# A change to a kernel

A Trainium2 kernel in raw Bass. Each change is traced through the code before it is run; then its result is given, and at the end why.

## The inputs

From the reference program:

~~~python
D_MODEL = 1024
BATCH = 1
SEQ = 512
DEPTH = 1
HEAD_DIM = 64
HEADS_PER_GROUP = 4
DILATION_GROUPS = ((128, 1), (512, 4), (2048, 16))
N_GROUPS = len(DILATION_GROUPS)
N_ATTN_HEADS = N_GROUPS * HEADS_PER_GROUP
ATTN_WIDTH = N_ATTN_HEADS * HEAD_DIM
ATTN_OUT_WIDTH = HEADS_PER_GROUP * HEAD_DIM
QUERY_BLOCK = 128
CONV_WIDTH = D_MODEL // 2
CONV_KERNEL = 31
N_BRANCHES = 2
SPLIT_POINTS = (ATTN_WIDTH, 2 * ATTN_WIDTH, 3 * ATTN_WIDTH, 3 * ATTN_WIDTH + 2 * CONV_WIDTH)
IN_COLS = 3 * ATTN_WIDTH + 2 * CONV_WIDTH + N_BRANCHES * D_MODEL
N_BUCKETS = 32
MAX_DISTANCE = 2048
N_EXPERTS = 16
N_EXPERT_GROUPS = 4
EXPERTS_PER_GROUP = N_EXPERTS // N_EXPERT_GROUPS
TOP_K = 2
D_FF_EXPERT = D_MODEL
MOE_BLOCK = 128
ALPHA = (2 * DEPTH) ** 0.25
BETA = (8 * DEPTH) ** -0.25
LN_EPS = 1e-5
kernel_name = "hybrid_dilated_attn_conformer_grouped_moe_deepnorm"
_drawn_inputs = setup_inputs
def setup_inputs(seed: int = 0) -> dict:
    key = jax.random.key(seed)
    ks = jax.random.split(key, 18)
    f32 = jnp.float32
    def nrm(k, shape, fan_in, scale=1.0):
        return jax.random.normal(k, shape, f32) * (scale * fan_in ** -0.5)
    def gain(k, shape):
        return 1.0 + 0.02 * jax.random.normal(k, shape, f32)
    def small(k, shape):
        return 0.02 * jax.random.normal(k, shape, f32)
    x = jax.random.normal(ks[0], (BATCH, SEQ, D_MODEL), f32)
    w_in = nrm(ks[1], (DEPTH, D_MODEL, IN_COLS), D_MODEL)
    w_in = w_in.at[..., 2 * ATTN_WIDTH:3 * ATTN_WIDTH].multiply(BETA)
    return {
        "x": x,
        "w_in": w_in,
        "w_attn_out": nrm(ks[2], (DEPTH, ATTN_OUT_WIDTH, D_MODEL), ATTN_OUT_WIDTH),
        "w_conv_out": nrm(ks[3], (DEPTH, CONV_WIDTH, D_MODEL), CONV_WIDTH),
        "w_o": nrm(ks[4], (DEPTH, D_MODEL, D_MODEL), D_MODEL, BETA),
        "conv_w": nrm(ks[5], (DEPTH, CONV_KERNEL, CONV_WIDTH), CONV_KERNEL),
        "conv_b": small(ks[6], (DEPTH, CONV_WIDTH)),
        "conv_ln_g": gain(ks[7], (DEPTH, CONV_WIDTH)),
        "conv_ln_b": small(ks[8], (DEPTH, CONV_WIDTH)),
        "ln_mix_g": gain(ks[9], (DEPTH, D_MODEL)),
        "ln_mix_b": small(ks[10], (DEPTH, D_MODEL)),
        "expert_w_gate_up": nrm(ks[11], (DEPTH, N_EXPERTS, D_MODEL, 2 * D_FF_EXPERT), D_MODEL, BETA),
        "expert_w_down": nrm(ks[12], (DEPTH, N_EXPERTS, D_FF_EXPERT, D_MODEL), D_FF_EXPERT, BETA),
        "ln_ffn_g": gain(ks[13], (DEPTH, D_MODEL)),
        "ln_ffn_b": small(ks[14], (DEPTH, D_MODEL)),
        "router_w": nrm(ks[15], (D_MODEL, N_EXPERTS), D_MODEL),
        "rel_bias": 0.5 * jax.random.normal(ks[16], (N_BUCKETS, N_ATTN_HEADS), f32),
    }
def setup_inputs(seed=0):
    import zlib
    import numpy as np
    out = dict(_drawn_inputs(seed))
    spreads = {}
    factors = {'conv_b': 6.404,
     'conv_ln_g': 25.363,
     'conv_ln_b': 64.631,
     'ln_ffn_g': 20.876,
     'ln_ffn_b': 21.752,
     'rel_bias': 20.761,
     'ln_mix_b': 2.702,
     'w_attn_out': 3.86}
    for name, (base, spread) in spreads.items():
        noise = np.random.default_rng([zlib.crc32(name.encode()), seed]).standard_normal(out[name].shape)
        drawn = base * np.exp(spread * noise) if base else spread * noise
        out[name] = __import__('jax').numpy.asarray(drawn.astype(out[name].dtype))
    for name, factor in factors.items():
        out[name] = (out[name] * factor).astype(out[name].dtype)
    return out
~~~

## The kernel

This version passes the check below. Parts that the changes do not touch are left out, as marked.

~~~python
from contextlib import ExitStack
import math
import numpy as np
import concourse.bass as bass
from concourse import mybir
F32 = mybir.dt.float32
F32R = mybir.dt.float32r
I32 = mybir.dt.int32
ALU = mybir.AluOpType
ACT = mybir.ActivationFunctionType
AX = mybir.AxisListType
P = 128
D = 1024
S = 512
NT = S // P
# ... lines 16 to 20 left out
GW = HPG * HD
# ... lines 22 to 27 left out
NE = 16
# ... lines 29 to 34 left out
CH = 2048
CC = CH // KT
RM, HM = 3, 2
RE = 16
AHEAD = 2
GU, DN = 8, 4
TAB = 32
MAXOV = TAB - 1 - NE
HALF = P // 2
STRIP = 32
STACK = 32 + HPG
FRONT = KT // 2
SHARE = (2, 3, 1, 1, 1, 4, 2, 6, 1, 3, 3, 3, 3, 3, 2, 2)
WIDE = 7
BY_PLACE = (0, 1, WIDE, 5, 9, 10, 11, 12, 13, 6, 14, 15, 2, 3, 4, 8)
FIXED = NE - 1
SECOND = TAB - 1
SKIP = 8 * S
STEPS = [(i, half) for i in range(FIXED) for half in ((None,) if SHARE[i] <= 3 else (0, 1))]
EXTRA = len(STEPS) - FIXED
# ... lines 55 to 65 left out
    i, half = STEPS[j]
# ... lines 67 to 74 left out
    gate, down, at = [], [], 0
    for j, (i, half) in enumerate(STEPS):
# ... lines 77 to 82 left out
GATE_AT, DOWN_AT, STATIC = chunk_places()
SPLIT = {GATE_AT[j] + c for j, (_, half) in enumerate(STEPS) if half is not None for c in range(gates(half))}
# ... lines 85 to 88 left out
    for half in range(2):
# ... lines 90 to 125 left out
    plan, at = {}, 0
# ... lines 127 to 138 left out
def build(nc, x, w_in, w_attn_out, w_conv_out, w_o, conv_w, conv_b, conv_ln_g, conv_ln_b,
# ... lines 140 to 142 left out
    with ctx:
        base = (nc.sbuf_base + 63) // 64 * 64
        KB = 1024
        def at(name, shape, dt, kb):
            return nc.alloc_sbuf_tensor_at(name, shape, dt, offset=base + int(kb * KB)).ap()
        def sem(name):
            return ctx.enter_context(nc.semaphore(name))
# ... lines 150 to 178 left out
        RAW_KB = (184.5, 160, 168.5, 176.5, 152, 40, 48, 32, 56, 72, 64, 80, 0, 8, 16, 24)
        raw_e = [at(f"raw_e{s}", [P, CH], F32, RAW_KB[s]) for s in range(RE)]
        raw_0 = at("raw_0", [P, CH], F32, 112)
        raw_1 = [at(f"raw_1{k}", [P, D], F32, (120, 148)[k]) for k in range(2)]
        xe = [at(f"xe{s}", [P, D], F32, (104, 108)[s]) for s in range(2)]
        xe2 = at("xe2", [HALF, D], F32, 112)
# ... lines 185 to 190 stand in the diff
        x1T = [at("x1T0", [P, D], F32, 128), at("x1T1", [P, D], F32, 132)]
        strip = at("strip", [P, 3, 512], F32, 136)
        hT = [at(f"hT{s}", [P, 3, 4, 2, STRIP], F32, (142, 130)[s]) for s in range(2)]
        gate_diag = at("gate_diag", [P, 2, NT, P], F32, 112)
        xt_strip = [at(f"xt_strip{s}", [P, KT * (3, 6)[s] * STRIP], F32, (145, 124)[s]) for s in range(2)]
        yt = [at(f"yt{t}", [P, 2, D], F32, (0, 8, 16, 24)[t]) for t in range(NT)]
# ... lines 197 to 199 left out
        def tiny(name, shape, dt=F32):
            n = int(np.prod(shape[1:])) * 4
            t = at(name, shape, dt, small[0])
            small[0] += (n + 31) // 32 * 32 / KB
            return t
# ... lines 205 to 207 left out
        iota = tiny("iota", [P, P])
# ... lines 209 to 211 left out
        cst = tiny("cst", [P, 112])
# ... lines 213 to 233 left out
        gwt = tiny("gwt", [P, 2, NT])
# ... lines 235 to 238 left out
        lshift = tiny("lshift", [P, NE])
        nmr = tiny("nmr", [P, NT, 1])
        warm = tiny("warm", [P, 1])
        ex = tiny("ex", [P, 8, NE])
# ... lines 243 to 257 stand in the diff
        pairs_r = at("pairs_r", [STACK, 2, P], F32R, 110)
        mxT = at("mxT", [HPG, S], F32, 118)
        assert base + small[0] * KB <= nc.sbuf_usable_end, small
        ps = ctx.enter_context(nc.psum_tensor("ps", [P, 8, S], F32)).ap()
        grow = nc.dram_tensor("grow", [HPG, NG, GTW], F32).ap()
# ... lines 263 to 269 stand in the diff
        M_USES = [len(range(SHARED[s], NM, RM)) if s in SHARED else 0 for s in range(RE)]
        front_in, front_hi, front_lo = sem("front_in"), sem("front_hi"), sem("front_lo")
        hi_ready, lo_ready = sem("hi_ready"), sem("lo_ready")
        chunk_used = sem("chunk_used")
# ... lines 274 to 280 stand in the diff
        mix_split = sem("mix_split")
        proj_done, proj_evac, pair_used = sem("proj_done"), sem("proj_evac"), sem("pair_used")
        glu_sig, glu_done = sem("glu_sig"), sem("glu_done")
        conv_op = sem("conv_op")
        att_s, s_add, s_max, att_exp, r_den, att_p = (sem(n) for n in
                                                      ("att_s", "s_add", "s_max", "att_exp", "r_den", "att_p"))
        att_t, pt_evac, att_o, o_evac = sem("att_t"), sem("pt_evac"), sem("att_o"), sem("o_evac")
        ln_den, lse_ready, lse_T, mixv, mix_exp, mix_F, mixc, aT_sum, aT_hi, aT_ready = (
            sem(n) for n in ("ln_den", "lse_ready", "lse_T", "mixv", "mix_exp", "mix_F", "mixc", "aT_sum", "aT_hi",
                             "aT_ready"))
        cT_done, cstat, cnorm, cb_T, c_silu, c_hi, c_ready = (
            sem(n) for n in ("cT_done", "cstat", "cnorm", "cb_T", "c_silu", "c_hi", "c_ready"))
        sig1, sig0 = sem("sig1"), sem("sig0")
        mcv, mga, merged_sum, m_hi, m_ready = (sem(n) for n in ("mcv", "mga", "merged_sum", "m_hi", "m_ready"))
        xr_in, wo_done, wo_used, lnv, x1_ready = (
            sem(n) for n in ("xr_in", "wo_done", "wo_used", "lnv", "x1_ready"))
        x1_T, x1T_sb, logits, rv, r_exp, sel_ready, rank_mm, tables = (
            sem(n) for n in ("x1_T", "x1T_sb", "logits", "rv", "r_exp", "sel_ready", "rank_mm", "tables"))
        newton, residual = sem("newton"), sem("residual")
        ln1_scaled, ln1_gain = sem("ln1_scaled"), sem("ln1_gain")
        rwv, rw_sum, nmr_ready = sem("rwv"), sem("rw_sum"), sem("nmr_ready")
        row_T, row_sb, x1n_out = (sem(n) for n in ("row_T", "row_sb", "x1n_out"))
        diag_ready, sum_ready, fin_last, hT_moved = (
            sem(n) for n in ("diag_ready", "sum_ready", "fin_last", "hT_moved"))
        pool_set, lnf_in = sem("pool_set"), sem("lnf_in")
        idv, sel_blk, idx_mm = (sem(n) for n in ("idv", "sel_blk", "idx_mm"))
        xe_in = [sem(f"xe_in{s}") for s in range(2)]
        xe_late, second, xe_T, xt_ready = (sem(n) for n in ("xe_late", "second", "xe_T", "xt_ready"))
        silu_done, he_ready, he_T, hT_ready = (sem(n) for n in ("silu_done", "he_ready", "he_T", "hT_ready"))
        yc_ready, ye_ready, y_late, ye_free = (sem(n) for n in ("yc_ready", "ye_ready", "y_late", "ye_free"))
        y_out = [sem(f"y_out{s}") for s in range(2)]
        slots_clear, dest_ready, slots_out, slots_in, pidx = (
            sem(n) for n in ("slots_clear", "dest_ready", "slots_out", "slots_in", "pidx"))
        steps_begun = sem("steps_begun")
        fin_s, fv, fin_ready, lgv, crstd, lrstd, frstd, csd, lsd, fsd = (
            sem(n) for n in ("fin_s", "fv", "fin_ready", "lgv", "crstd", "lrstd", "frstd", "csd", "lsd", "fsd"))
        out_st = sem("out_st")
# ... lines 318 to 345 left out
            flat = xt_strip[i % 2] if isinstance(i, int) else xt_strip[1]
            return flat[:, 0:KT * n].rearrange("p (k c) -> p k c", c=n)
        def wide_rows(i, g, o):
# ... lines 349 to 354 stand in the diff
        block = ctx.enter_context(nc.Block())
        @block.sync
        def _(sp):
            def fetch(slot, src):
                dst = raw_e[slot]
                if len(src.shape) == 3:
                    dst = dst.rearrange("p (k c) -> p k c", k=2)
                sp.dma_start(dst, src).then_inc(raw_in[slot], 16)
            def fetch_half(slot, src):
                dst = raw_e[slot].rearrange("p (k t c) -> p k t c", k=2, t=2)
                for k in range(2):
                    sp.dma_start(dst[:, k], src[:, k]).then_inc(raw_in[slot], 16)
# ... lines 367 to 375 left out
            def load(p, src):
                sp.wait_ge(chunk_used, freed_by(p) + 1)
# ... lines 378 to 381 left out
            def load_late(p, slot, src):
                sp.wait_ge(chunk_used, p - 11)
                fetch(slot, src)
            sp.dma_start(ident, c_square[0]).then_inc(sq_in, 16)
            for t in range(NT):
                sp.dma_start(xt[:, t], x_v[:, t]).then_inc(token_in[t], 16)
            for n in range(NM):
# ... lines 389 to 400 left out
                dst, src = in_tiles(raw_m[n % RM], n), mixer_source(n)
                if n == 0:
                    sp.dma_start(dst[:, 0:FRONT], src[:, 0:FRONT]).then_inc(front_in, 16)
                    dst, src = dst[:, FRONT:], src[:, FRONT:]
# ... lines 405 to 415 left out
            sp.wait_ge(wo_used, 3)
            for slot in (8, 9):
                fetch(slot, early[slot])
            sp.wait_ge(wo_done, NT)
# ... lines 420 to 423 left out
            sp.wait_ge(tables, 1)
# ... lines 425 to 434 left out
            nblk = sp.value_load(eti[0:1, TAB:TAB + 1], min_val=0, max_val=MAXOV) + NE
            with sp.Fori(FIXED, nblk) as i:
                cur = sp.value_load(eti[0:1, bass.ds(i, 1)], min_val=0, max_val=NE - 1)
                prev = sp.value_load(eti[0:1, bass.ds(i - 1, 1)], min_val=0, max_val=NE - 1)
                for c in range(GU):
                    load_late(i * 12 + LATE + c, c, gate_source(cur, None, c))
                for c in range(DN):
                    load_late(i * 12 + LATE + GU + c, GU + c, down_source(prev, c))
            final = sp.value_load(eti[0:1, bass.ds(nblk - 1, 1)], min_val=0, max_val=NE - 1)
            for c in range(DN):
                load_late(nblk * 12 - 4 + c, c, down_source(final, c))
            sp.wait_ge(chunk_used, nblk * 12 - 9)
            for j, v in enumerate((ln_ffn_g, ln_ffn_b)):
# ... lines 448 to 454 stand in the diff
            for t in range(NT):
                if t < NT - 1:
                    sp.wait_ge(fin_ready, t + 1)
                else:
                    sp.wait_ge(fin_last, 1)
                sp.dma_start(out_v[t], ot[t]).then_inc(out_st, 16)
            sp.wait_ge(out_st, 16 * NT)
# ... lines 462 to 467 stand in the diff
            pool.dma_start(cwt_rows[TAPS + 1:TAPS + 2], conv_ln_g).then_inc(cw_in, 16)
            pool.dma_start(cwt_rows[TAPS + 2:TAPS + 3], conv_ln_b).then_inc(cw_in, 16)
            pool.dma_start(btab, c_bucket).then_inc(tab_in, 16)
# ... lines 471 to 474 left out
            for g in range(NG):
                pool.dma_start(bass.AP(gtab.tensor, g * HPG * P * GTW, [[GTW, P], [P * GTW, HPG], [1, GTW]]),
                               bass.AP(grow.tensor, g * GTW, [[0, P], [NG * GTW, HPG], [1, GTW]])).then_inc(gt_out, 16)
            pool.wait_ge(gt_out, 16 * NG)
            for a in range(2):
                pool.dma_start(bm[:, a], bass.AP(gtab.tensor, a * P * GTW + P - 1,
                                                     [[GTW - 1, P], [2 * P * GTW, 2], [1, 2 * P]])
                               ).then_inc(bm_in, 16)
# ... lines 483 to 494 stand in the diff
            pool.memset(xe[1], 0.0).then_inc(pool_set, 1)
            pool.wait_ge(cleared, 2)
            pool.dma_start(slotd.rearrange("(s i) c -> s (i c)", s=P), empty).then_inc(slots_clear, 16)
# ... lines 498 to 500 left out
            def fetch_rows(dst, index, table, done):
                pool.indirect_dma_start(dst, None, table, bass.IndirectOffsetOnAxis(index, 0),
                                        bounds_check=S - 1, oob_is_err=False).then_inc(done, 16)
            def store_rows(index, src, done):
                pool.indirect_dma_start(yd, bass.IndirectOffsetOnAxis(index, 0), src, None,
                                        bounds_check=2 * S - 1, oob_is_err=False).then_inc(done, 16)
            def gather(i):
# ... lines 508 to 530 stand in the diff
            pool.wait_ge(slots_clear, 16)
            pool.wait_ge(dest_ready, 1)
            for t in range(NT):
                for k in range(2):
                    pool.indirect_dma_start(slotd, bass.IndirectOffsetOnAxis(dsti[:, k, t:t + 1], 0), rows[:, t, k], None,
                                            bounds_check=P * TAB - 1, oob_is_err=False).then_inc(slots_out, 16)
            pool.wait_ge(slots_out, 16 * 2 * NT)
            pool.dma_start(slots, slotd.rearrange("(s i) c -> s (i c)", s=P)).then_inc(slots_in, 16)
            pool.wait_ge(slots_in, 16)
            gather(2)
            for i in range(1, FIXED - 1):
                gather(i + 2)
                scatter(i - 1)
            scatter(FIXED - 2)
            pool.wait_ge(tables, 1)
            nblk = pool.value_load(eti[0:1, TAB:TAB + 1], min_val=0, max_val=MAXOV) + NE
# ... lines 547 to 553 stand in the diff
                pool.sem_inc(steps_begun, 1)
                store_rows(sidx[0:HALF], ye[0][0:HALF], y_late)
                pool.wait_ge(y_late, (i - FIXED + 2) * 16)
                pool.sem_inc(ye_free, 1)
# ... lines 558 to 570 stand in the diff
                pe.matmul(dst, a1, b1, start=first, stop=False)
                pe.matmul(dst, a2, b2, start=False, stop=False)
            def with_lo(dst, a, b, last):
                return pe.matmul(dst, a, b, start=False, stop=last)
            pe.wait_ge(pool_set, 1)
# ... lines 576 to 890 left out
            def gate_chunk(i, c, w, xt, bank):
                for g in range(strips_of(i)):
                    for s in range(4):
                        at_ = slice(s * STRIP, (s + 1) * STRIP)
# ... lines 895 to 897 left out
            def half_gate_chunk(i, c, w, xt, bank):
                for k in (2 * c, 2 * c + 1):
                    for g in range(strips_of(i)):
                        for s in range(4):
                            at_ = slice(s * STRIP, (s + 1) * STRIP)
# ... lines 903 to 907 left out
            def down_chunk(i, c, w, h):
                for g in range(strips_of(i)):
                    for k in range(2):
                        for o in range(2):
                            at_ = slice((2 * k + o) * STRIP, (2 * k + o + 1) * STRIP)
# ... lines 913 to 917 left out
            def last_down_chunk(c, w, h):
                for k in (2 * c, 2 * c + 1):
                    for g in range(SHARE[FIXED]):
                        for s in range(4):
                            at_ = slice(s * STRIP, (s + 1) * STRIP)
                            col = k % 2 * D + s * 256
                            mm = pe.matmul(ps[at_, 0, g * 256:(g + 1) * 256], h[:, g, k % 4, k // 4],
                                           w[:, col:col + 256], start=(k == 0 and g == 0), stop=(k == KT - 1),
                                           skip_group_check=True)
                mm.then_inc(chunk_used, 1)
            def half_down_chunk(i, half, c, w, h):
                for k in (2 * c, 2 * c + 1):
                    for g in range(strips_of(i)):
                        for s in range(4):
                            at_ = slice(s * STRIP, (s + 1) * STRIP)
# ... lines 933 to 995 left out
            USES = [M_USES[s] + sum(1 + (q in SPLIT) for q in range(STATIC) if ring_slot(q) == s)
                    for s in range(RE)]
            def late_gate_up(i):
                pe.wait_ge(xt_ready, i)
                pe.wait_ge(he_ready, i + EXTRA)
                for c in range(GU):
                    pe.wait_ge(raw_in[c], (i - FIXED + USES[c] + 1) * 16)
                    gate_chunk(i, c, raw_e[c], rows_of(i), gate_bank(i))
                transpose_rows(i + 1, i + EXTRA)
            def late_down(i, first, nth, h, following=None):
                pe.wait_ge(hT_ready, i + EXTRA + 1)
                pe.wait_ge(ye_ready, i)
                if following is not None:
                    pe.wait_ge(hT_moved, following - FIXED + 1)
                    pe.sem_inc(steps_begun, 1)
                for c in range(DN):
                    pe.wait_ge(raw_in[first + c], (nth + USES[first + c]) * 16)
                    last_down_chunk(c, raw_e[first + c], h)
                    if following is not None and c == DN - 2:
                        transpose_hidden(following + EXTRA, following + 1)
# ... lines 1016 to 1018 left out
                gate_up(j)
                down(j - 1)
            pe.wait_ge(tables, 1)
            nblk = pe.value_load(eti[0:1, TAB:TAB + 1], min_val=0, max_val=MAXOV) + NE
# ... lines 1023 to 1046 stand in the diff
                act.wait_ge(raw_in_m[n % RM], 16 * (n // RM + 1))
                if n == PAIR + HM:
                    act.wait_ge(pair_used, 2)
                elif HM <= n < 24 + HM:
# ... lines 1051 to 1053 left out
                act.activation(hi_m[n % HM], raw_m[n % RM], ACT.Copy).then_inc(hi_ready, 1)
            def deviation(t, wait, n, done):
                act.wait_ge(wait, n)
                act.activation(sd[:, t], mv[:, t, 1:2], ACT.Sqrt, bias=cst[:, 36:37]).then_inc(done, 1)
            act.wait_ge(sq_in, 16)
            cut_at = FRONT * CC
            for k in range(KT):
                act.wait_ge(xT_done, k + 1)
                act.activation(xh[:, k], ps[:, k], ACT.Copy).then_inc(xh_ready, 1)
                if k == 1:
                    act.wait_ge(front_in, 16)
                    act.activation(hi_m[0][:, 0:cut_at], raw_m[0][:, 0:cut_at], ACT.Copy).then_inc(front_hi, 1)
            act.wait_ge(raw_in_m[0], 16)
            act.activation(hi_m[0][:, cut_at:], raw_m[0][:, cut_at:], ACT.Copy).then_inc(hi_ready, 1)
            def evacuate(s):
# ... lines 1069 to 1075 left out
                elif s in (12, 13):
                    act.activation(vv[0][:, 2 * (s - 12):2 * (s - 12) + 2],
                                   ps[:, s % 2].rearrange("p (i c) -> p i c", i=2), ACT.Copy).then_inc(proj_evac, 1)
# ... lines 1079 to 1111 left out
            def outputs_T(u):
# ... lines 1113 to 1116 left out
                src = ps[:, 6, 0:2 * P].rearrange("p (m c) -> p m c", m=2)
                act.activation(tokens(oT[:, g], g, i), src, ACT.Copy).then_inc(o_evac, 1)
            for s in range(58):
                n, first, last = chunk_of_step(s)
# ... lines 1121 to 1209 left out
            def rows(i):
                act.wait_ge(xe_T, i)
                n = min(slots_of(i), P)
                dst = rows_of(i)
                for k in range(KT):
                    ins = act.activation(dst[:, k, 0:n], ps[:, 6 + k // 4, k % 4 * n:(k % 4 + 1) * n], ACT.Identity,
                                         scale=gb[:, 0, k:k + 1], bias=gb[:, 1, k:k + 1])
                if isinstance(i, int) and i == WIDE:
                    for k in range(KT):
                        ins = act.activation(dst[:, k, P:P + HALF], ps[:, 5, k * HALF:(k + 1) * HALF], ACT.Identity,
                                             scale=gb[:, 0, k:k + 1], bias=gb[:, 1, k:k + 1])
                ins.then_inc(xt_ready, 1)
            def output(i, used):
                n = strips_of(i)
                act.wait_ge(chunk_used, used)
                if not (isinstance(i, int) and i == 0):
                    act.wait_ge(ye_ready, i)
                if not isinstance(i, int):
                    act.wait_ge(ye_free, i - FIXED + 2)
                    for g in range(n):
                        for o in range(2):
                            ins = act.activation(ye[0][g * STRIP:(g + 1) * STRIP, o * 256:(o + 1) * 256],
                                                 ps[o * STRIP:(o + 1) * STRIP, 0, g * 256:(g + 1) * 256], ACT.Copy)
                elif n <= 3:
                    ins = act.activation(strip[0:HALF, 0:n], ps[HALF:P, 0:n], ACT.Copy)
                else:
                    act.wait_ge(y_out[i % 2], i // 2 * 16)
                    for g in range(n):
                        for o in range(2):
                            ins = act.activation(wide_rows(i, g, o),
                                                 ps[o * STRIP:(o + 1) * STRIP, g // 2, g % 2 * 256:(g % 2 + 1) * 256],
                                                 ACT.Copy)
                ins.then_inc(yc_ready, 1)
# ... lines 1243 to 1248 stand in the diff
                for k in range(KT):
                    col = k % 4 * P + k // 4 * n0
                    ins = act.activation(rows_of(0)[:, k], ps[:, 7, col:col + n0], ACT.Identity,
                                         scale=gb[:, 0, k:k + 1], bias=gb[:, 1, k:k + 1])
                    if k % 2:
                        ins.then_inc(row_sb, 1)
            picked()
            turned()
            act.activation(warm, cst[:, 36:37], ACT.Silu)
            rows(1)
            silu(0, GU)
            for j in range(1, len(STEPS)):
                i, half = STEPS[j]
                silu(j, GATE_AT[j] + gates(half))
                if half != 0:
                    rows(i + 1)
                before, part = STEPS[j - 1]
                if part != 0:
                    output(before, DOWN_AT[j - 1] + downs(part))
            act.wait_ge(tables, 1)
            nblk = act.value_load(eti[0:1, TAB:TAB + 1], min_val=0, max_val=MAXOV) + NE
            with act.Fori(FIXED, nblk) as i:
                silu(i + EXTRA, i * 12 + LATE + GU)
# ... lines 1272 to 1278 stand in the diff
                    act.wait_ge(frstd, 3 * t + 3)
                    act.wait_ge(lgv, t + 1)
                    act.activation(ot[t], ot[t], ACT.Copy, scale=rstd[:, t]).then_inc(fin_s, 1)
        @block.vector
        def _(dve):
# ... lines 1284 to 1301 left out
            def conv(ops):
                for j, k in ops:
                    t = conv_at[0]
                    w = cwt[:, j, k:k + 1]
                    src = hg[:, j, k:k + S]
                    if k == 0:
                        dve.wait_ge(glu_done, j + 1)
                        dve.wait_ge(cw_ready, 1)
                        dve.wait_ge(cleared, 1)
# ... lines 1311 to 1328 left out
            def add_bias(u):
# ... lines 1330 to 1336 left out
                dst = sc[:, u % 2, :, :, 0:w]
                bias = bm12[:, g - 1] if g else bm if w > P else bm[:, :, :, P:2 * P]
                src = ps[:, 2:4, 0:2 * w].rearrange("p a (m w) -> p a m w", m=2)
# ... lines 1340 to 1360 left out
            for s in range(59):
                n, first, last = chunk_of_step(min(s, 57))
# ... lines 1363 to 1489 left out
            def link(ins):
                rv_at[0] += 1
                ins.then_inc(rv, 1)
                dve.wait_ge(rv, rv_at[0])
# ... lines 1494 to 1496 left out
            for t in range(NT):
                dve.wait_ge(logits, t + 1)
                ins = dve.scalar_tensor_tensor(pr[:, t], ps[:, 2 * t, 0:NE], rstd[:, t, 0:1], lshift, ALU.mult, ALU.add)
# ... lines 1500 to 1536 left out
            def gate_weights():
                link(dve.tensor_tensor(c4[:, 6], c4[:, 4], c4[:, 5], ALU.add))
                link(dve.reciprocal(c4[:, 6], c4[:, 6]))
                link(dve.tensor_tensor(gwt, c4[:, 4:6], c4[:, 6:7].to_broadcast([P, 2, NT]), ALU.mult))
# ... lines 1541 to 1568 left out
            def slot_addresses():
                first, more, which = dest[:, 0], dest[:, 1], dest[:, 2]
# ... lines 1571 to 1573 left out
                link(dve.tensor_tensor(steps, past.rearrange("p t e -> p (t e)").unsqueeze(2).to_broadcast([P, NT * NE, 6]),
                                       cst[:, 89:95].unsqueeze(1).to_broadcast([P, NT * NE, 6]), ALU.is_ge))
                link(dve.tensor_reduce(which.rearrange("p t e -> p (t e)"), steps, AX.X, ALU.add))
                link(dve.scalar_tensor_tensor(more, past, float(TAB), over_t(start), ALU.mult, ALU.add))
                link(dve.scalar_tensor_tensor(more, which, float(1 - HALF * TAB), more, ALU.mult, ALU.add))
                link(dve.scalar_tensor_tensor(first, rank, float(TAB), over_t(pos), ALU.mult, ALU.add))
                link(dve.tensor_scalar(which, rank, float(P), float(SECOND - WIDE - P * TAB), ALU.is_ge, ALU.mult))
                link(dve.tensor_tensor(first, first, which, ALU.add))
                link(dve.scalar_tensor_tensor(more, more, float(FIXED), first, ALU.add, ALU.subtract))
                link(dve.scalar_tensor_tensor(more, past, 0.0, more, ALU.is_ge, ALU.mult))
                link(dve.tensor_tensor(first, first, more, ALU.add))
# ... lines 1585 to 1591 stand in the diff
                link(dve.tensor_tensor(wide, pos.unsqueeze(1).to_broadcast([P, TAB, NE]), at_, ALU.is_equal))
                link(dve.tensor_tensor(wide, wide, ids16.unsqueeze(1).to_broadcast([P, TAB, NE]), ALU.mult))
                link(dve.tensor_reduce(etf[:, 0:TAB], wide, AX.X, ALU.add))
# ... lines 1595 to 1599 left out
                link(dve.tensor_tensor(etf[:, FIXED:FIXED + NE], etf[:, FIXED:FIXED + NE], tmp, ALU.add))
                dve.tensor_copy(eti, etf).then_inc(tables, 1)
            def select(i):
                for t in range(NT):
                    ins = dve.tensor_scalar(pe_sel[:, i, t], iota, rank[:, t, i:i + 1], sel[:, t, i:i + 1],
                                            ALU.is_equal, ALU.mult)
                ins.then_inc(sel_blk, 1)
            def indices():
# ... lines 1608 to 1610 left out
                dve.tensor_scalar(idz, idf, 0.0, 8192.0, ALU.is_equal, ALU.mult).then_inc(idv, 1)
# ... lines 1612 to 1614 left out
                dve.tensor_copy(gidx, idf[:, 0:1]).then_inc(idv, 1)
            def two_banks(bank, parts=slice(0, P)):
                return ps[parts, bank:bank + 2].rearrange("p a c -> p (a c)")
            def multiply(j):
# ... lines 1619 to 1621 left out
                dve.tensor_tensor(gate, gate, ps[HALF:P, bank:bank + n], ALU.mult).then_inc(he_ready, 1)
            def hidden(j):
                n = banks_of(j)
                dve.wait_ge(he_T, j + 1)
                dst = hT[j % 2] if isinstance(j, int) else hT[1]
                dve.tensor_copy(dst[:, 0:n].rearrange("p g b h c -> p (g b h c)"), two_banks(6)[:, 0:n * 256]
                                ).then_inc(hT_ready, 1)
            def output(i, used=None):
                n = strips_of(i)
                dst = ye[i % 2] if isinstance(i, int) else ye[0]
                if isinstance(i, int):
                    dve.wait_ge(yc_ready, i + 1)
                else:
                    dve.wait_ge(chunk_used, used)
                    dve.wait_ge(ye_free, i - FIXED + 2)
                if isinstance(i, int) and i >= 2:
                    dve.wait_ge(y_out[i % 2], i // 2 * 16)
                if not isinstance(i, int):
                    for g in range(n):
                        for o in range(2, 4):
                            if g == n - 1 and o == 3:
                                dve.wait_ge(yc_ready, i + 1)
                            ins = dve.tensor_copy(ye[0][g * STRIP:(g + 1) * STRIP, o * 256:(o + 1) * 256],
                                                  ps[o * STRIP:(o + 1) * STRIP, 0, g * 256:(g + 1) * 256])
                elif n <= 3:
                    for g in range(n):
                        for o in range(2):
                            at_ = slice(o * STRIP, (o + 1) * STRIP)
                            ins = dve.tensor_tensor(dst[g * STRIP:(g + 1) * STRIP, o * 512:(o + 1) * 512],
                                                    ps[at_, g], strip[at_, g], ALU.add)
                else:
                    for g in range(n):
                        for o in range(2, 4):
                            ins = dve.tensor_copy(wide_rows(i, g, o),
                                                  ps[o * STRIP:(o + 1) * STRIP, g // 2, g % 2 * 256:(g % 2 + 1) * 256])
                ins.then_inc(ye_ready, 1)
# ... lines 1658 to 1661 left out
            def shift():
# ... lines 1663 to 1665 left out
                for t in range(NT):
                    dve.wait_ge(x1_ready, t + 1)
                    dve.tensor_scalar(x1[:, t], x1[:, t], ALPHA, None, ALU.mult).then_inc(residual, 1)
            def gate_diagonals():
                dve.wait_ge(x1_ready, NT)
                for k in range(2):
                    for t in range(NT):
                        ins = dve.tensor_scalar(gate_diag[:, k, t], ident, gwt[:, k, t:t + 1], None, ALU.mult)
                ins.then_inc(diag_ready, 1)
            select(0)
            select(1)
            counts()
# ... lines 1678 to 1685 stand in the diff
            dve.wait_ge(x1n_out, 16 * NT)
            dve.engine_nop().then_inc(hT_moved, 1)
            for j in range(1, len(STEPS)):
                multiply(j)
                hidden(j)
                before, part = STEPS[j - 1]
                if part != 0:
                    output(before)
# ... lines 1694 to 1699 left out
            nblk = dve.value_load(eti[0:1, TAB:TAB + 1], min_val=0, max_val=MAXOV) + NE
            with dve.Fori(FIXED, nblk) as i:
                multiply(i + EXTRA)
                hidden(i + EXTRA)
# ... lines 1704 to 1710 stand in the diff
                dve.tensor_tensor(ot[t], ot[t], lnf[:, 1], ALU.add).then_inc(fin_ready, 1)
            for t in range(NT):
                for half in range(2):
                    dve.wait_ge(sum_ready, 2 * t + half + 1)
                    dve.bn_stats(stats[:, t, half], ps[:, SUM_BANK[t] + half]).then_inc(fv, 1)
# ... lines 1716 to 1718 left out
                dve.scalar_tensor_tensor(ot[t], two_banks(SUM_BANK[t]), mv[:, t, 0:1], lnf[:, 0], ALU.subtract, ALU.mult
# ... lines 1720 to 1738 left out
    for place, at in enumerate(BY_PLACE):
# ... lines 1740 to 1785 left out
~~~

## The check

Each version is built for the chip and then run in the instruction-level simulator with its race detector on. The run must end, and the outputs must be finite and agree with the reference within bounds. A version can fail by a data race, a semaphore race, a deadlock, NaN or inf, wrong values, a read of memory that it has not written, or a refusal by the build. The simulator fills memory that was never written with NaN and refuses most reads of bytes that still belong to an earlier tile.

## Change 1, to the kernel above

~~~diff
--- before.py
+++ after.py
@@ -185,6 +185,9 @@
         ye2 = at("ye2", [HALF, D], F32, 112)
         ye = [at(f"ye{s}", [P, D], F32, (116, 120)[s]) for s in range(2)]
         pick = at("pick", [P, 512], F32, 192.5)
+        zeros = at("zeros", [P, 512], F32, 192.5)
+        last_pick = at("last_pick", [P, NT, P], F32, 192.5)
+        ye_last = at("ye_last", [P, 512], F32, 120)
         pe_sel = at("pe_sel", [P, 2, NT, P], F32, 128)
         wide = at("wide", [P, TAB, NE], F32, 132)
         wide2 = at("wide2", [P, TAB, NE], F32, 134)
@@ -243,15 +246,17 @@
         dest = tiny("dest", [P, 3, NT, NE])
         dst4 = tiny("dst4", [P, 2, NT])
         dsti = tiny("dsti", [P, 2, NT], I32)
-        rows = tiny("rows", [P, NT, 2, 2], I32)
+        rows = tiny("rows", [P, NT, 2, 3], I32)
         etf = tiny("etf", [P, TAB + 1])
         eti = tiny("eti", [P, TAB + 1], I32)
         idf = tiny("idf", [P, 2])
         idz = tiny("idz", [P, 2])
         gidx = tiny("gidx", [P, 1], I32)
         sidx = tiny("sidx", [P, 1], I32)
-        empty = tiny("empty", [P, 2 * TAB], I32)
-        slots = tiny("slots", [P, 2 * TAB], I32)
+        empty = tiny("empty", [P, 3 * TAB], I32)
+        slots = tiny("slots", [P, 3 * TAB], I32)
+        last_slots = tiny("last_slots", [P, 3], I32)
+        last_at = tiny("last_at", [P, NT + 2])
         rwg = tiny("rwg", [P, KT, NE])
         lsT = at("lsT", [HPG, NG, S], F32, 112)
         lsR = at("lsR", [STACK, NG, S], F32R, 104)
@@ -263,7 +268,7 @@
         gtab = nc.dram_tensor("gtab", [NG * HPG, P, GTW], F32).ap()
         x1n = nc.dram_tensor("x1n", [S, D], F32).ap()
         yd = nc.dram_tensor("yd", [2 * S, D], F32).ap()
-        slotd = nc.dram_tensor("slotd", [P * TAB, 2], I32).ap()
+        slotd = nc.dram_tensor("slotd", [P * TAB, 3], I32).ap()
         raw_in_m = [sem(f"raw_in_m{s}") for s in range(RM)]
         SHARED = {5: 1, 6: 2, 7: 0}
         raw_in = [raw_in_m[SHARED[s]] if s in SHARED else sem(f"raw_in{s}") for s in range(RE)]
@@ -274,7 +279,8 @@
         token_in = [sem(f"token_in{t}") for t in range(NT)]
         sq_in, tab_in, cw_in, ln_in, small_in = (sem(n) for n in
                                                        ("sq_in", "tab_in", "cw_in", "ln_in", "small_in"))
-        cleared, ahead_in = sem("cleared"), sem("ahead_in")
+        cleared, ahead_in, yd_clear, last_in, last_ready = (
+            sem(n) for n in ("cleared", "ahead_in", "yd_clear", "last_in", "last_ready"))
         cw_T, cw_ready = sem("cw_T"), sem("cw_ready")
         xT_done, xh_ready, xl_ready = sem("xT_done"), sem("xh_ready"), sem("xl_ready")
         gt_mm, gt_sb, grow_out, gt_out, bm_in = (sem(n) for n in ("gt_mm", "gt_sb", "grow_out", "gt_out", "bm_in"))
@@ -349,6 +355,11 @@
             tile = ye[i % 2] if g < 4 else ye2
             return tile[g % 4 * STRIP:(g % 4 + 1) * STRIP, o * 256:(o + 1) * 256]
         SUM_BANK = (2, 4, 6, 0)
+        def last_piece(g, o):
+            first = o // 2 * HALF + g * STRIP
+            dst = ye_last[first:first + STRIP, o % 2 * 256:(o % 2 + 1) * 256]
+            src = ps[o * STRIP:(o + 1) * STRIP, 0, g * 256:(g + 1) * 256]
+            return dst, src
         def landed(p):
             s = ring_slot(p)
             return 16 * (M_USES[s] + sum(1 + (q in SPLIT) for q in range(p + 1) if ring_slot(q) == s))
@@ -448,7 +459,7 @@
                 sp.dma_start(lnf[:, j], bass.AP(v.tensor, 0, [[0, P], [1, D]])).then_inc(lnf_in, 16)
             sp.wait_ge(y_out[0], FIXED // 2 * 16)
             sp.wait_ge(y_out[1], FIXED // 2 * 16)
-            sp.wait_ge(y_late, (nblk - FIXED + 1) * 16)
+            sp.wait_ge(y_late, (nblk - FIXED) * 16)
             sp.wait_ge(second, 32)
             for t in range(NT):
                 sp.dma_start(yt[t], yd_v[t]).then_inc(token_in[t], 16)
@@ -462,6 +473,7 @@
         @block.gpsimd
         def _(pool):
             pool.memset(ones, 1.0).then_inc(pool_set, 1)
+            pool.memset(zeros, 0.0).then_inc(pool_set, 1)
             pool.wait_ge(front_in, 16)
             pool.dma_start(cwt_rows[0:TAPS], conv_w[0]).then_inc(cw_in, 16)
             pool.dma_start(cwt_rows[TAPS:TAPS + 1], conv_b).then_inc(cw_in, 16)
@@ -483,12 +495,16 @@
                 for g in (1, 2):
                     pool.dma_start(bm12[:, g - 1, a], bass.AP(gtab.tensor, (HPG * g + a) * P * GTW + 2 * P - 1,
                                                              [[GTW - 1, P], [2 * P * GTW, 2], [1, P]])).then_inc(bm_in, 16)
+            pool.wait_ge(pool_set, 2)
             pool.dma_start(upper, c_square[1]).then_inc(small_in, 16)
             pool.dma_start(iota, c_square[2]).then_inc(small_in, 16)
             pool.dma_start(cst, c_square[3, :, 0:112]).then_inc(small_in, 16)
             pool.dma_start(spair, c_square[4, 0:2 * HPG, :].rearrange("(h m) c -> h m c", m=2)).then_inc(small_in, 16)
             pool.dma_start(rw, router_w.rearrange("(k p) e -> p k e", p=P)).then_inc(small_in, 16)
             pool.dma_start(gb, ln_mix_columns).then_inc(small_in, 16)
+            for t in range(2 * NT):
+                pool.dma_start(yd[t * P:(t + 1) * P].rearrange("p (h c) -> p h c", h=2),
+                               zeros.unsqueeze(1).to_broadcast([P, 2, 512])).then_inc(yd_clear, 16)
             pool.wait_ge(m_ready, KT)
             pool.dma_start(x1, x_v).then_inc(xr_in, 16)
             pool.memset(xe[0], 0.0).then_inc(pool_set, 1)
@@ -508,23 +524,24 @@
                 n = min(slots_of(i), P)
                 if i >= 3:
                     pool.wait_ge(xe_T, i - 2)
-                fetch_rows(xe[i % 2][0:n], slots[0:n, 2 * i:2 * i + 1], x1n, xe_in[i % 2])
+                fetch_rows(xe[i % 2][0:n], slots[0:n, 3 * i:3 * i + 1], x1n, xe_in[i % 2])
                 if i == WIDE:
                     pool.wait_ge(chunk_used, DOWN_AT[0] + DN)
-                    fetch_rows(xe2, slots[0:HALF, 2 * SECOND:2 * SECOND + 1], x1n, second)
+                    fetch_rows(xe2, slots[0:HALF, 3 * SECOND:3 * SECOND + 1], x1n, second)
             def scatter(i):
                 n = min(slots_of(i), P)
                 pool.wait_ge(ye_ready, i + 1)
-                store_rows(slots[0:n, 2 * i + 1:2 * i + 2], ye[i % 2][0:n], y_out[i % 2])
+                store_rows(slots[0:n, 3 * i + 1:3 * i + 2], ye[i % 2][0:n], y_out[i % 2])
                 if i == WIDE:
-                    store_rows(slots[0:HALF, 2 * SECOND + 1:2 * SECOND + 2], ye2, second)
+                    store_rows(slots[0:HALF, 3 * SECOND + 1:3 * SECOND + 2], ye2, second)
                 elif i == WIDE + 1:
                     pool.wait_ge(second, 32)
                     pool.dma_start(lnm, bass.AP(ln_mix_g.tensor, 0, [[0, P], [1, D]])).then_inc(ln_in, 16)
                 elif i == WIDE + 3:
                     pool.wait_ge(ln1_gain, NT)
                     pool.dma_start(lnm, bass.AP(ln_mix_b.tensor, 0, [[0, P], [1, D]])).then_inc(ln_in, 16)
-            pool.wait_ge(pool_set, 3)
+            pool.wait_ge(pool_set, 4)
+            pool.wait_ge(yd_clear, 16 * 2 * NT)
             pool.wait_ge(x1n_out, 16 * NT)
             pool.wait_ge(idv, 4)
             fetch_rows(xe[1], gidx, x1n, xe_in[1])
@@ -547,7 +564,7 @@
             pool.wait_ge(y_out[0], FIXED // 2 * 16)
             pool.sem_inc(ye_free, 1)
             def store_last(i, copies):
-                pool.tensor_copy(sidx[0:HALF], slots[0:HALF, bass.ds(2 * i + 1, 1)]).then_inc(pidx, 1)
+                pool.tensor_copy(sidx[0:HALF], slots[0:HALF, bass.ds(3 * i + 1, 1)]).then_inc(pidx, 1)
                 pool.wait_ge(ye_ready, i + 1)
                 pool.sem_inc(steps_begun, 1)
                 pool.wait_ge(pidx, copies)
@@ -558,13 +575,16 @@
             with pool.Fori(FIXED, nblk) as i:
                 pool.wait_ge(xe_T, i)
                 pool.sem_inc(steps_begun, 1)
-                pool.tensor_copy(gidx[0:HALF], slots[0:HALF, bass.ds(2 * i + 2, 1)]).then_inc(pidx, 1)
+                pool.tensor_copy(gidx[0:HALF], slots[0:HALF, bass.ds(3 * i + 3, 1)]).then_inc(pidx, 1)
                 pool.wait_ge(pidx, (i - FIXED) * 2 + 1)
                 pool.sem_inc(steps_begun, 1)
                 fetch_rows(xe[1][0:HALF], gidx[0:HALF], x1n, xe_late)
                 pool.sem_inc(steps_begun, 1)
                 store_last(i - 1, (i - FIXED) * 2 + 2)
-            store_last(nblk - 1, (nblk - FIXED) * 2 + 1)
+            for side in range(2):
+                pool.dma_start(last_slots[side * HALF:(side + 1) * HALF],
+                               slotd.rearrange("(s i) c -> i s c", s=P)[bass.ds(nblk - 1, 1), 0:HALF]
+                               .rearrange("a s c -> (a s) c")).then_inc(last_in, 16)
         @block.tensor
         def _(pe):
             def with_hi(dst, a1, b1, a2, b2, first):
@@ -1023,24 +1043,40 @@
             with pe.Fori(FIXED, nblk) as i:
                 late_gate_up(i)
                 late_down(i - 1, GU, i - FIXED + 1, hT[0], i)
-            late_down(nblk - 1, 0, nblk - FIXED + 1, hT[1])
-            def add_rows(t, rows, stationary, last):
-                for half in range(2):
-                    mm = pe.matmul(ps[:, SUM_BANK[t] + half], stationary, rows[:, half * 512:(half + 1) * 512],
-                                   start=False, stop=last)
-                    if last:
-                        mm.then_inc(sum_ready, 1)
-            pe.wait_ge(residual, NT)
-            pe.wait_ge(diag_ready, 1)
-            pe.wait_ge(ye_ready, nblk)
-            for t in range(NT):
+            def add_residual(t):
                 for half in range(2):
                     pe.matmul(ps[:, SUM_BANK[t] + half], ident, x1[:, t, half * 512:(half + 1) * 512],
                               start=True, stop=False)
+            pe.wait_ge(residual, NT)
+            pe.wait_ge(hT_ready, nblk + EXTRA)
+            add_residual(0)
+            pe.wait_ge(ye_ready, nblk - 1)
+            for c in range(DN):
+                pe.wait_ge(raw_in[c], (nblk - FIXED + 1 + USES[c]) * 16)
+                last_down_chunk(c, raw_e[c], hT[1])
+                if c == 0:
+                    add_residual(1)
+            add_residual(2)
+            def add_rows(t, rows, stationary):
+                for half in range(2):
+                    pe.matmul(ps[:, SUM_BANK[t] + half], stationary, rows[:, half * 512:(half + 1) * 512],
+                              start=False, stop=False)
+            def add_last(t):
+                for half in range(2):
+                    at_ = slice(half * HALF, (half + 1) * HALF)
+                    pe.matmul(ps[:, SUM_BANK[t] + half], last_pick[at_, t], ye_last[at_], start=False, stop=True
+                              ).then_inc(sum_ready, 1)
+            pe.wait_ge(diag_ready, 1)
             for t in range(NT):
+                if t == NT - 1:
+                    add_residual(t)
                 pe.wait_ge(token_in[t], 32)
-                add_rows(t, yt[t][:, 0], gate_diag[:, 0, t], False)
-                add_rows(t, yt[t][:, 1], gate_diag[:, 1, t], True)
+                add_rows(t, yt[t][:, 0], gate_diag[:, 0, t])
+                add_rows(t, yt[t][:, 1], gate_diag[:, 1, t])
+                if t == 0:
+                    pe.wait_ge(last_ready, 1)
+                    pe.wait_ge(ye_ready, nblk)
+                add_last(t)
         @block.scalar
         def _(act):
             def cut(n):
@@ -1243,6 +1279,7 @@
             n0 = slots_of(0)
             def picked():
                 act.wait_ge(row_T, 1)
+                act.wait_ge(yd_clear, 16 * 2 * NT)
                 act.activation(pick, ps[:, 6], ACT.Copy).then_inc(row_sb, 1)
             def turned():
                 act.wait_ge(row_T, 2)
@@ -1272,7 +1309,13 @@
                 rows(i + 1)
                 output(i - 1, i * 12 + LATE + GU + DN)
             act.activation(warm, cst[:, 36:37], ACT.Sqrt)
-            output(nblk - 1, nblk * 12)
+            act.wait_ge(chunk_used, nblk * 12)
+            act.wait_ge(y_out[1], FIXED // 2 * 16)
+            for g in range(SHARE[FIXED]):
+                for o in (0, 2):
+                    dst, src = last_piece(g, o)
+                    ins = act.activation(dst, src, ACT.Copy)
+            ins.then_inc(yc_ready, 1)
             for t in range(NT):
                 deviation(t, fv, 3 * t + 3, fsd)
                 if t + 1 < NT:
@@ -1585,7 +1628,9 @@
                 for k, oh in enumerate((oh1, oh2)):
                     link(dve.tensor_tensor(which, oh, first, ALU.mult))
                     link(dve.tensor_reduce(dst4[:, k], which, AX.X, ALU.add))
-                link(dve.tensor_copy(rows.rearrange("p t k c -> p (t k c)"), cst[:, 72:88]))
+                link(dve.tensor_copy(rows[:, :, :, 0:2].rearrange("p t k c -> p (t k) c"),
+                                     cst[:, 72:88].rearrange("p (a c) -> p a c", c=2)))
+                link(dve.tensor_copy(rows.bitcast(F32)[:, :, :, 2], gwt.rearrange("p k t -> p t k")))
                 dve.tensor_copy(dsti, dst4).then_inc(dest_ready, 1)
             def block_table():
                 at_ = iota[:, 0:TAB].unsqueeze(2).to_broadcast([P, TAB, NE])
@@ -1678,8 +1723,8 @@
             indices()
             order_experts()
             block_table()
+            gate_weights()
             slot_addresses()
-            gate_weights()
             multiply(0)
             hidden(0)
             dve.wait_ge(row_T, 1)
@@ -1704,7 +1749,24 @@
                 output(i - 1, i * 12 + LATE + GU + DN)
                 dve.wait_ge(hT_ready, i + EXTRA + 1)
                 dve.tensor_copy(hT[0][:, 0:SHARE[FIXED]], hT[1][:, 0:SHARE[FIXED]]).then_inc(hT_moved, 1)
-            output(nblk - 1, nblk * 12)
+            dve.wait_ge(last_in, 32)
+            dve.wait_ge(yd_clear, 16 * 2 * NT)
+            link(dve.tensor_copy(last_at[:, NT:NT + 1], last_slots[:, 0:1]))
+            for t in range(NT):
+                link(dve.tensor_scalar(last_at[:, t:t + 1], last_at[:, NT:NT + 1], float(-t * P), None, ALU.add))
+            for t in range(NT):
+                ins = dve.tensor_scalar(last_pick[:, t], iota, last_at[:, t:t + 1], last_slots.bitcast(F32)[:, 2:3],
+                                        ALU.is_equal, ALU.mult)
+            ins.then_inc(last_ready, 1)
+            dve.wait_ge(chunk_used, nblk * 12)
+            dve.wait_ge(y_out[1], FIXED // 2 * 16)
+            for g in range(SHARE[FIXED]):
+                for o in (1, 3):
+                    if g == SHARE[FIXED] - 1 and o == 3:
+                        dve.wait_ge(yc_ready, nblk)
+                    dst, src = last_piece(g, o)
+                    ins = dve.tensor_copy(dst, src)
+            ins.then_inc(ye_ready, 1)
             dve.wait_ge(lnf_in, 32)
             def add_shift(t):
                 dve.wait_ge(fin_s, t + 1)
~~~

### Trace

1. Hunks in order.
 - New tiles: `zeros` and `last_pick` at 192.5 (under `pick`), `ye_last` at 120 (under `ye[1]`).
 - `rows`, `empty`, `slots`, `slotd` go from 2 to 3 words per entry. `last_slots` and `last_at` are new tiny tiles.
 - Semaphores `yd_clear`, `last_in`, `last_ready`.
 - Helper `last_piece`, reading bank 0.
 - SP: the `y_late` target drops by 16.
 - Pool: memset of `zeros`, eight DMAs clearing `yd`, stride 3 in the index columns, `pool_set` 3 to 4, final store replaced by two loads of `last_slots`.
 - PE: residual matmuls move around the final down projection; `add_last` is new.
 - ACT: `picked` waits on `yd_clear`; the final output goes to `ye_last`.
 - DVE: third column of `rows`, `gate_weights` before `slot_addresses`, `last_pick`, final output to `ye_last`.

2. Space. The tiny growth is 32 + 128 + 128 + 32 + 32 = 352 bytes. The start of `small[0]` and several sizes are left out, so no total can be formed. The other new tiles are overlays.

3. `zeros` at 192.5 is 512*4 = 2 KiB, the same bytes as `pick`. `raw_e[0]` ends at 184.5 + 8 = 192.5, so it does not touch them. The memset is followed by `pool.wait_ge(pool_set, 2)` before the DMAs read it. `picked` overwrites only after `act.wait_ge(yd_clear, 16 * 2 * NT)` = 128, and 8 DMAs of 16 give 128. Any earlier tenant of 192.5 in the omitted allocations is not visible.

4. `pool_set` now counts ones 1, zeros 2, `xe[0]` 3, `xe[1]` 4. Can PE's `wait_ge(pool_set, 1)` be met by zeros? The ones memset precedes it on Pool's FIFO, so value 1 comes from ones. Pool's later wait became 4. Another waiter in omitted lines cannot be checked.

5. Clearing `yd`: t = 0..7 covers rows 0..1023, each [P, 2, 512] from a broadcast source; a source may repeat. Scatters come after `pool.wait_ge(yd_clear, 16 * 2 * NT)`, and the Trainium skill's DMA page says that the full increment means that the data has landed. SP's read follows Pool's stores through `y_out` and `y_late`, hence the clear too. Rows belonging to the unstored last block read 0, and the gate times 0 adds nothing.

6. Slot table. `rows[:, :, :, 0:2]` has steps t 6, k 3, so (t k) merges with step 3. `cst[:, 72:88]` as [8, 2] matches. Column 2 takes `gwt` rearranged to [P, 4, 2], with fp32 bits written through `bitcast(F32)`. Was `gwt` computed before? `gate_weights()` now runs first and its last op is under `link`. Does it spoil something for `slot_addresses`? It writes `c4[:, 6]` and `gwt`; the printed address lines use `dest`, `steps`, `past`, `rank` and `pos`. Three lines there are left out. Pool reads `rows` after `dest_ready`, whose increment follows both linked copies.
 Index columns: gather 3i, scatter 3i+1, second block 93 and 94. The loop's last fetch, at i = nblk-1 = 30, reads column 3*30+3 = 93, inside 96.

7. Semaphore counts at nblk = 16: the Pool loop runs i = 15 alone and stores block 14, so `y_late` = 16; SP waits (16-15)*16 = 16. At nblk = 18, i = 15, 16, 17 store 14, 15, 16, giving 48; SP waits 48. `ye_free` loses its last increment; its last needed value, for i = nblk-2, is nblk-15, supplied by the initial 1 plus nblk-16 completed stores. The final output no longer waits for it. The printed lines show no waiter on `steps_begun`.

8. `last_slots`. Each DMA reads slotd row s*32 + (nblk-1) for s = 0..63, 3 words, into partitions 0..63 and then 64..127. `slotd` is complete, since Pool waited for `slots_out` and `slots_in`. The `(a s)` merge has a = 1, so it leaves one step of 96 words. `last_in` reaches 32, which DVE awaits. An empty slot holds whatever `empty` was filled with; that memset is left out. With `SKIP` = 4096, minus up to 384, no iota column matches and the product is 0.

9. `last_pick[p, t, c]` = (c == token - 128t) * gate. `last_at` is linked after each write. As the stationary operand [slot, token] it places gate * row at its token. Pointer scalars are both fp32. Is `pick` still being read? Its use for block 0 precedes `multiply(0)` and all later steps through PE's chain, long before this point, although PE's reading line is omitted. DVE also waits for `yd_clear`.

10. `ye_last`. `last_piece`: o = 0, 1 go to partitions 0..63, columns 0..511; o = 2, 3 go to partitions 64..127 with model columns 512..1023. g = 0, 1 give slot rows 0..31 and 32..63. With `SHARE[15]` = 2, all 128 x 512 elements are written. `add_last` half 0 uses partitions 0..63 and half 1 uses 64..127 for both operands, so they agree. Scatter 13 is the last reader of `ye[1]`: scatters 1, 3..13 give 7*16 = 112, and both engines wait for `FIXED // 2 * 16` = 112. Whether `ot` or `lnf` lies at 120 is left out.

11. Bank 0 is read by ACT in quadrants 0 and 2 and by DVE in 1 and 3. The Trainium skill's PSUM page says that different quadrants of one bank run clean together. DVE's final piece waits for `yc_ready` nblk, so `ye_ready` nblk covers ACT's writes too.

12. Early residuals. `add_residual(0)` writes banks 2 and 3 after `hT_ready` nblk+EXTRA. That count means the last `hidden` has read bank 6, and the last `multiply`, with its silu, is past its gate bank. Banks 4 and 5, then 6 and 7, are free likewise; the `rows(nblk)` read of 6 and 7 must precede the hidden transpose, whose wait sits in omitted lines but was needed for its own write. `add_residual(3)` starts bank 0 only at t = 3, after `ye_ready` nblk was waited at t = 0. The final down projection keeps its `ye_ready` nblk-1 and raw waits with identical values. Each residual group starts once in its own bank, so no start clears another residual group.

13. Two row tiles in `add_last`: half 0 writes SUM_BANK[t] and half 1 writes SUM_BANK[t]+1. Different row tiles of one tiling mode may not write the same bank and quadrant at one time; these do not. At t+1 the banks differ again. `sum_ready` gains 2 per t, matching `2 * t + half + 1`.

14. Deadlock? Pool's `last_slots` loads follow the store of block nblk-2, which needs `ye_ready` nblk-1 from DVE's loop, already issued before DVE waits for `last_in`. PE reaches `last_ready` only after its down projection, and DVE's production of it needs neither. SP's loads of `yt` need `y_late` only and use 0..32 KB, slots 12..15, which the late loop does not load. No cycle.

15. NaN by 0 times a stale row? Unfilled xe rows keep zeros or old finite rows, since `xe` was memset, so the products are 0.

16. Forecast: nothing printed fails. The riskiest new access is the `ye_last` write over `ye[1]`, closed by `wait_ge(y_out[1], FIXED // 2 * 16)`. Residual risk lies in omitted tenants of 120 and 192.5, omitted `pool_set` waiters and the space total. A pass is expected.

Verdict before the run: it passes the check (chance of passing: 77 in 100).

### Result

The version passed the check.

## Why change 1 passed

A near version failed with a data race:

~~~text
PsumBankConflict: PSUM bank conflict (core 0): DVE READ(ps) and the earlier PE WRITE(ps) both use PSUM bank 0, partitions 64-95, and nothing orders them: the earlier instruction is PE instruction #4500 and engine DVE is only synchronized with PE instructions through #4491.
Prior Instruction I-7054 :  PE Matmult out=[dt.float32@ps_set+262400:[[4096, 32], [1, 256]]] in=[dt.float32@raw_e0_84_set+512:[[2048, 128], [1, 256]], dt.float32@hT1_120_set+256:[[768, 128], [1, 32]]] start_tensor_calc=False stop_tensor_calc=False tile_size=(128, 32) tile_position=(0, 64) 
[cut]
~~~

From that version to this one:

~~~diff
--- before.py
+++ after.py
@@ -1051,4 +1051,5 @@
             pe.wait_ge(hT_ready, nblk + EXTRA)
             add_residual(0)
+            pe.wait_ge(ye_ready, nblk - 1)
             for c in range(DN):
                 pe.wait_ge(raw_in[c], (nblk - FIXED + 1 + USES[c]) * 16)
~~~

The passing kernel's `late_down(nblk-1, ...)` held `pe.wait_ge(ye_ready, i)`. The change removes that call, writes the last down projection inline, and keeps the guard as `pe.wait_ge(ye_ready, nblk - 1)` before `last_down_chunk`.

It is needed because of DVE's order in its loop: `hidden(i + EXTRA)`, then `output(i - 1, ...)`. At i = nblk-1, `hidden` raises `hT_ready` to nblk+EXTRA before `output(nblk - 2)` has read `ps[..., 0, ...]`. So `pe.wait_ge(hT_ready, nblk + EXTRA)` frees neither bank 0 nor its old sums. The raw-chunk waits say nothing about DVE. `ye_ready` nblk-1 is raised by the last copy of that output, and DVE's `yc_ready` wait covers ACT's share as well.

The near version lacks only this wait. Its message names a matmul on bank 0, partitions 64-95, reading `raw_e0` and `hT1` at +256. That is chunk c = 0, k = 0, g = 1, s = 2 of the last projection. The DVE read is likely an o = 2 copy of `output(nblk - 2)`, since the final `last_piece` reads wait for `chunk_used` nblk*12. The rule, that PE and DVE accesses to one bank and quadrant need an order, comes from the message and agrees with the Trainium skill's PSUM page. A chip run is not run.

The trace in hindsight. The forecast was right. Step 12 holds the deciding fact in one clause ("keeps its `ye_ready` nblk-1"), but does not say that `hidden` precedes `output` on DVE, so `hT_ready` alone would leave bank 0 in use. Step 16 ranked `ye_last` as riskiest instead. Step 14 is false in "SP's loads of `yt` need `y_late` only": they also follow `y_out[0]` and `y_out[1]` at 112 each, `second` at 32 and SP's earlier `chunk_used` waits. Its no-cycle conclusion stands, as DVE's `last_in` wait feeds none of these. Steps 2, 3, 4, 8, 9, 10 and 12 leaned on left-out lines: the space total, tenants of 192.5 and 120, `pool_set` waiters, the fill of `empty`, PE's use of `pick`, and the rows/transpose order. The pass settles these for the simulator only.

To carry over. When a helper call that opens with waits is replaced by inline code with other matmuls mixed in, list each wait of the helper and check which reader of the reused PSUM bank it held back, since a count raised earlier in the same engine's loop does not cover a later read.
